# A change to a kernel

A Trainium2 kernel in raw Bass. Each change is traced through the code before it is run; then its result is given, and at the end why.

## The inputs

From the reference program:

~~~python
D_MODEL = 1024
BATCH = 1
SEQ = 512
DEPTH = 1
DEC_BATCH = 8
DEC_SEQ = 4
PAST_LEN = 256
PAGE_SIZE = 128
GDN_HEADS = 8
GDN_HEAD_DIM = 64
GDN_WIDTH = GDN_HEADS * GDN_HEAD_DIM
CONV_WIDTH = 4
CONV_DIM = 3 * GDN_WIDTH
GDN_CHUNK = 64
FOX_HEADS = 8
FOX_HEAD_DIM = 64
FOX_WIDTH = FOX_HEADS * FOX_HEAD_DIM
Q_BLOCK = 128
N_EXPERTS = 64
N_GROUPS = 8
TOPK_GROUPS = 4
TOP_K = 8
EXPERT_FF = 256
SHARED_FF = 256
ROUTED_SCALE = 2.5
DEEPNORM_ALPHA = (2.0 * DEPTH) ** 0.25
DEEPNORM_BETA = (8.0 * DEPTH) ** -0.25
LN_EPS = 1e-5
RMS_EPS = 1e-6
IN_SIZES = (CONV_DIM, GDN_WIDTH, GDN_HEADS, GDN_HEADS, FOX_WIDTH, FOX_WIDTH, FOX_WIDTH, FOX_HEADS, D_MODEL, D_MODEL)
N_IN = sum(IN_SIZES)
kernel_name = 'hybrid_gdn_fox_moe_deepnorm_adaln_step'
~~~

The reference program's inputs, by name, type and shape:

~~~text
x_prompt: float32 [1, 512, 1024]
x_sample: float32 [8, 4, 1024]
c_prompt: float32 [1, 1024]
c_sample: float32 [8, 1024]
cache_k: float32 [1, 20, 128, 8, 64]
cache_v: float32 [1, 20, 128, 8, 64]
cache_logf: float32 [1, 20, 128, 8]
state_ssm: float32 [1, 8, 8, 64, 64]
state_conv: float32 [1, 8, 3, 1536]
page_table: int32 [8, 2]
w_ada: float32 [1, 1024, 6144]
b_ada: float32 [1, 6144]
w_in: float32 [1, 1024, 5656]
conv_w: float32 [1, 4, 1536]
gdn_a_log: float32 [1, 8]
gdn_dt_bias: float32 [1, 8]
gdn_norm_g: float32 [1, 64]
fox_f_bias: float32 [1, 8]
w_branch_a: float32 [1, 512, 1024]
w_branch_b: float32 [1, 512, 1024]
w_out: float32 [1, 1024, 1024]
ln1_g: float32 [1, 1024]
ln1_b: float32 [1, 1024]
w_router: float32 [1, 1024, 64]
router_bias: float32 [1, 64]
w_gate: float32 [1, 64, 1024, 256]
w_up: float32 [1, 64, 1024, 256]
w_down: float32 [1, 64, 256, 1024]
ws_gate: float32 [1, 1024, 256]
ws_up: float32 [1, 1024, 256]
ws_down: float32 [1, 256, 1024]
ln2_g: float32 [1, 1024]
ln2_b: float32 [1, 1024]
~~~

## The kernel

This version passes the check below. Parts that the changes do not touch are left out, as marked.

~~~python
import numpy as np
import concourse.bass as bass
from concourse import mybir
F32 = mybir.dt.float32
I32 = mybir.dt.int32
U32 = mybir.dt.uint32
ALU = mybir.AluOpType
ACT = mybir.ActivationFunctionType
AX = mybir.AxisListType
P = 128
D = 1024
KD = D // P
# ... lines 13 to 24 left out
E, GRP, TOPG, TOPK = 64, 8, 4, 8
# ... lines 26 to 45 left out
UNITS, LOADS = [], []
# ... lines 47 to 50 left out
for blk in range(4):
    heavy, wide, three = iter(range(2)), iter(range(3)), iter(range(3))
    for kind in ("TNXPWTWXPTWN" if blk == 0 else ("XPTWNWTXPTWN", "XPTWTWNXPTW")[blk % 2]):
        n = len(LOADS)
        if kind == "X":
            r = 4 * next(heavy) + blk
            LOADS.append(r)
            UNITS.append((r, segments(P, (n, P))))
        elif kind == "P":
            LOADS.append(WIDE + r)
            UNITS.append((WIDE + r, segments(64, (n - 1, 64), (n, 64))))
        elif kind == "W":
            LOADS.append(HEAVY + 4 * next(wide) + blk)
            UNITS.append((LOADS[-1], segments(P, (n, P))))
        elif kind == "T":
            i = 4 * next(three) + blk
            LOADS += [THREE + i, SMALL + i]
            UNITS.append((THREE + i, segments(QUAD, (n, 96), (n + 1, QUAD))))
        else:
            i = next(pairs)
            LOADS += [PAIRED + i, PAIRED + 6 + i]
# ... lines 72 to 77 left out
        self.sem, self.n = nc.alloc_semaphore(name), 0
        Tick.live.append(self)
    def inc(self, ins, by=1):
        ins.then_inc(self.sem, by)
        self.n += by
        return self.n
# ... lines 84 to 87 left out
def build(nc, A, O):
    Tick.live.clear()
    sb = nc.alloc_sbuf_tensor("arena", [P, 53200], F32)
# ... lines 91 to 135 left out
    R = const(CW * DS)
# ... lines 137 to 638 left out
    def load_pages(sp, b):
        for g in range(NPG):
            page = sp.value_load(A["page_table"][b:b + 1, g:g + 1], min_val=0, max_val=NPHYS - 1)
# ... lines 642 to 645 left out
    with nc.Block() as block:
# ... lines 647 to 703 left out
        def _(sp):
# ... lines 705 to 716 left out
            for b in range(DB):
                for g in range(NPG):
                    page = sp.value_load(A["page_table"][b:b + 1, g:g + 1], min_val=0, max_val=NPHYS - 1)
# ... lines 720 to 1167 left out
    S = at(T2 + 6656, CW, HD)
# ... lines 1169 to 1570 left out
            for b in range(DB):
                so_back.inc(pool.dma_start(qkv_tm[DS * b:DS * b + DS, PT, 0:W].rearrange("p (h d) -> p h d", h=H),
                                           scr_o[b].rearrange("h t d -> t h d")), 16)
            pool.wait_ge(um_in.sem, 16 * NB * PT)
            for r, cols in halves_of:
                state_out.inc(pool.dma_start(out[:, :, cols], sS[r]), 16)
            pool.wait_ge(state_out.sem, 32)
            branch_in[1].inc(pool.dma_start(wbb, A["w_branch_b"][0].rearrange("(k p) n -> p k n", p=P)), 16)
    wo = at(T1 + 6912, KD, 512), at(0, KD, 512)
    x_back = Tick(nc, "x_loaded_again")
    wo_in = [Tick(nc, f"out_weights_loaded{i}") for i in range(2)]
    kept += [x_back, *wo_in]
    sqt = at(T2 + 512, W)
    on = [at(T2 + 1700 + 512 * i, W) for i in range(2)]
    ro_sum, ro_root, on_done, onT_mm, onT_sb = (Tick(nc, n) for n in (
        "out_squares_summed", "out_norms_rooted", "gated_out_done", "gated_outT_in_psum", "gated_outT_copied"))
    with nc.Block() as block:
        @block.vector
        def _(dve):
            step = chained(dve, vch)
            hd = lambda v: v.rearrange("p (h d) -> p h d", h=H)
            dve.wait_ge(so_back.sem, so_back.n)
            for t in (PT - 1, PT):
                x = qkv_tm[:, t, 0:W]
                step(nc.vector.tensor_tensor(sqt, x, x, ALU.mult))
                step(nc.vector.tensor_reduce(ro[:, t, :], hd(sqt), AX.X, ALU.add))
            done(ro_sum, nc.vector.tensor_scalar(ro, ro, 1.0 / HD, RMS_EPS, ALU.mult, ALU.add))
            dve.wait_ge(ro_root.sem, 1)
            step(nc.vector.reciprocal(ro, ro))
            for t in range(NT):
                if t >= 2:
                    dve.wait_ge(onT_mm.sem, t - 1)
                o = on[t % 2]
                step(nc.vector.tensor_tensor(hd(o), hd(qkv_tm[:, t, 0:W]), ro[:, t, :].unsqueeze(2).to_broadcast([P, H, HD]), ALU.mult))
                done(on_done, nc.vector.tensor_tensor(o, o, z_tm[:, t, :], ALU.mult))
        @block.tensor
        def _(pe):
            for t in range(NT):
                n = TOKS[t]
                if t == 0:
                    pe.wait_ge(branch_in[1].sem, 16)
                    yb_mm.inc(feature_major(wbb, 0, oTb, bank[4:6], CW))
                    yb_mm.inc(feature_major(wbb, 1, oTb, bank[6:8], CW))
                pe.wait_ge(on_done.sem, t + 1)
                if t >= 2:
                    pe.wait_ge(onT_sb.sem, t - 1)
                for cc in range(CW):
                    mm = nc.tensor.transpose(bank[t % 2][:, cc * n:(cc + 1) * n], on[t % 2][0:n, cc * P:(cc + 1) * P], ident[0:n, 0:n])
                onT_mm.inc(mm)
            keep_warm(bank[3][:, 0:P], 6)
        @block.scalar
        def _(act):
            act.wait_ge(ro_sum.sem, 1)
            ro_root.inc(nc.scalar.activation(ro, ro, ACT.Sqrt))
            for t in range(NT):
                n = TOKS[t]
                act.wait_ge(onT_mm.sem, t + 1)
                onT_sb.inc(nc.scalar.copy(oTa[:, :, t * P:t * P + n], bank[t % 2][:, 0:CW * n].rearrange("p (c n) -> p c n", c=CW)))
        @block.sync
        def _(sp):
            branch_in[0].inc(sp.dma_start(wba, A["w_branch_a"][0].rearrange("(k p) n -> p k n", p=P)), 16)
            x_back.inc(sp.dma_start(x_tm[:, 0:PT, :], A["x_prompt"][0].rearrange("(t p) d -> p t d", p=P)), 16)
            x_back.inc(sp.dma_start(x_tm[0:NS_TOK, PT, :], A["x_sample"].rearrange("b t d -> (b t) d")), 16)
            wo_in[0].inc(sp.dma_start(wo[0], wo_v[:, :, 0:512]), 16)
            sp.wait_ge(stored.sem, stored.n)
    next_phases()
    mod_g, mod_b = at(SLOT, 2, D), at(SLOT + 2 * D, 2, D)
    lng1, lnb1, mod_t = at(X0 + 9472, D), at(X0 + 10496, D), at(T1 + 4096, D)
    b_sc, b_sh = at(T1 + 5120, D), at(T1 + 11008, D)
    wr, rb, iotaE = at(X0 + 15872 + 4 * P, KD, E), at(X0 + 15872 + P, E), at(X0 + 15872 + P + E, E)
    d0 = X0 + 15872 + 9 * P
    dnext = [d0]
    def scratch(*dims, p=P, dt=None):
        v = at(dnext[0], *dims, p=p, dt=dt)
        dnext[0] += int(np.prod(dims))
        assert dnext[0] <= T2
        return v
    cycU = scratch(P, p=NS_TOK)
    gates = scratch(NT, 8)
    selm, key, scr5 = (scratch(NT, E) for i in range(3))
    a8, idxf, sk, wsum, junk = scratch(NT, 8), scratch(NT, 8), scratch(NT, 8), scratch(NT), scratch(E)
    idx8 = scratch(NT, 8, dt=U32)
    sig = scratch(NT, E)
    iotap, caps = scratch(1), scratch(1, p=E)
    assert dnext[0] <= DN_SLOT[4]
    tokval, ltg, ebase = scratch(NT, 8), scratch(8, 8), scratch(E)
    filler = at(dnext[0], E * LC // P)
    sbias, msk = (scratch(NT, E) for i in range(2))
    m8, eqm, gt8 = (scratch(NT, 8, 8) for i in range(3))
    gsc, rank8, v8 = (scratch(NT, 8) for i in range(3))
    adi, base = scratch(NT, 8, dt=U32), scratch(E)
    m1s, m2s, ent = scratch(OVER, p=E), scratch(OVER, p=E), scratch(2, p=E)
    nsort, keyp, rank = scratch(2, p=E), scratch(1, p=E), scratch(1, p=E)
    by_rank, excess, over, sums = scratch(2, p=E), scratch(1, p=E), scratch(1, p=E), scratch(2, p=E)
    order_i = scratch(1, p=E, dt=I32)
    order_row = scratch(E, p=1, dt=I32)
    tab_f, tab_i, count_i = scratch(2, p=OVER), scratch(2, p=OVER, dt=I32), scratch(1, p=E, dt=I32)
    keyf, cmp_, hot = (at(X0 + 15616 + E * i, E, p=E) for i in range(3))
    h2_d = nc.dram_tensor("h2_rows", (TOK, D), F32).ap()
    y_d = nc.dram_tensor("expert_rows", (TOK * TOPK, D), F32).ap()
    list_d = nc.dram_tensor("expert_lists", (E, LC), F32).ap()
    list_rows = list_d.rearrange("e (c o) -> (e c) o", o=1)
    order_d = nc.dram_tensor("expert_by_rank", (E, 1), I32).ap()
    over_d = nc.dram_tensor("overflow_table", (OVER, 2), I32).ap()
    count_d = nc.dram_tensor("overflow_count", (1, 1), I32).ap()
    fill_done, side_store, r_load, m_load = (Tick(nc, n) for n in ("fillers_done", "fillers_stored", "router_loaded", "mod_rows_loaded"))
    tokval_made, mod_ready = Tick(nc, "token_values_made"), Tick(nc, "mod_rows_ready")
    def load_mod(eng, dst, i, tick):
        cols = slice(D * i, D * i + D)
        tick.inc(eng.dma_start(dst[:, 0, :], mod_d[0:1, cols].broadcast_to([P, D])), 16)
        for t in range(DS):
            tick.inc(eng.dma_start(dst[t:NS_TOK:DS, 1, :], mod_d[1:DB + 1, cols]), 16)
    mT = at(T2, KD, TOK)
    ta, tb = (at(T2 + 4352 + TOK * i, TOK) for i in range(2))
    NG = 2
    sg = [at(T2 + 4352 + 2 * TOK * (1 + i), 2, TOK) for i in range(NG)]
    gate_in = [Tick(nc, f"gate_logits_loaded{i}") for i in range(NG)]
    sg_done, ta_done, tb_done = (Tick(nc, n) for n in ("gates_sigmoid", "branch_a_gated", "branch_b_gated"))
    with nc.Block() as block:
        @block.tensor
        def _(pe):
            pe.wait_ge(branch_in[0].sem, 16)
            for m in range(KD):
                for w, tick, free, rhs, b0 in ((wba, ya_mm, ta_done, oTa, 0), (wbb, yb_mm, tb_done, oTb, 4)):
                    if w is wbb and m < 2:
                        continue
                    b = b0 + 2 * (m % 2)
                    if m >= 2:
                        pe.wait_ge(free.sem, m - 1)
                    tick.inc(feature_major(w, m, rhs, bank[b:b + 2], CW))
        @block.gpsimd
        def _(pool):
            step = chained(pool, gch)
            fl = dict(allow_small_or_imprecise_dtypes=True)
            fill_done.inc(pool.memset(filler, float(FILL)))
            step(pool.memset(at(T2 + 7616, END - T2 - 7616), 0.0))
            step(pool.iota(iotaE, pattern=[[1, E]], base=0, channel_multiplier=0, **fl))
            step(pool.iota(iotap, pattern=[[1, 1]], base=0, channel_multiplier=1, **fl))
            step(pool.iota(ebase, pattern=[[LC, E]], base=1, channel_multiplier=0, **fl))
            step(pool.iota(tokval[:, 0:PT, :], pattern=[[P * TOPK, PT], [1, TOPK]], base=0, channel_multiplier=TOPK, **fl))
            step(pool.iota(tokval[:, PT, :], pattern=[[1, TOPK]], base=SEQ * TOPK, channel_multiplier=TOPK, **fl))
            step(pool.memset(ltg, 1.0))
            step(pool.affine_select(out=ltg, in_=ltg, compare_op=ALU.is_ge, fill=0.0, base=-1, pattern=[[1, 8], [-1, 8]], channel_multiplier=0))
            step(pool.memset(cycU, 1.0))
            c4 = cycU.rearrange("p (q i) -> p q i", q=4)
            step(pool.affine_select(out=c4, in_=c4, compare_op=ALU.is_ge, fill=0.0, base=-1, pattern=[[0, 4], [1, QUAD]], channel_multiplier=-1))
            for rows, cap in ((E, 32.0), (SMALL, 64.0), (WIDE, 96.0), (THREE, 128.0), (HEAVY, 192.0)):
                step(pool.memset(caps[0:rows], cap))
        @block.sync
        def _(sp):
            for m in range(KD):
                if m >= NG:
                    sp.wait_ge(tb_done.sem, m - NG + 1)
                gate_in[m % NG].inc(sp.dma_start(sg[m % NG], gate_d[m].rearrange("w p n -> p w n")), 16)
                if m == 1:
                    load_mod(sp, mod_g, 2, m_load)
                    load_mod(sp, mod_b, 1, m_load)
                    wo_in[1].inc(sp.dma_start(wo[1], wo_v[:, :, 512:1024]), 16)
        @block.scalar
        def _(act):
            step = chained(act, ach)
            m_load.inc(act.dma_start(lng1, A["ln1_g"].broadcast_to([P, D])), 16)
            m_load.inc(act.dma_start(lnb1, A["ln1_b"].broadcast_to([P, D])), 16)
            m_load.inc(act.dma_start(b_sc, A["b_ada"][0:1, 4 * D:5 * D].broadcast_to([P, D])), 16)
            m_load.inc(act.dma_start(b_sh, A["b_ada"][0:1, 3 * D:4 * D].broadcast_to([P, D])), 16)
            r_load.inc(act.dma_start(wr, A["w_router"][0].rearrange("(p k) n -> p k n", p=P)), 16)
            r_load.inc(act.dma_start(rb, A["router_bias"].broadcast_to([P, E])), 16)
            act.wait_ge(fill_done.sem, 1)
            side_store.inc(act.dma_start(list_d.rearrange("e (b c) -> (e b) c", b=P // E), filler), 16)
            for m in range(KD):
                act.wait_ge(gate_in[m % NG].sem, 16 * (m // NG + 1))
                sg_done.inc(nc.scalar.activation(sg[m % NG], sg[m % NG], ACT.Sigmoid))
        @block.vector
        def _(dve):
            step = chained(dve, vch)
            def later_modulation(step_of):
                i, part = divmod(step_of, 3)
                n = (P, NS_TOK)[i]
                if part == 0:
                    if i == 0:
                        dve.wait_ge(m_load.sem, m_load.n)
                    step(nc.vector.tensor_tensor(mod_g[0:n, i], mod_g[0:n, i], b_sc[0:n], ALU.add))
                    step(nc.vector.tensor_tensor(mod_b[0:n, i], mod_b[0:n, i], b_sh[0:n], ALU.add))
                elif part == 1:
                    step(nc.vector.scalar_tensor_tensor(mod_t[0:n], mod_g[0:n, i], 1.0, lnb1[0:n], ALU.add, ALU.mult))
                    step(nc.vector.tensor_tensor(mod_b[0:n, i], mod_b[0:n, i], mod_t[0:n], ALU.add))
                else:
                    done(mod_ready, nc.vector.scalar_tensor_tensor(mod_g[0:n, i], mod_g[0:n, i], 1.0, lng1[0:n], ALU.add, ALU.mult))
            def sample_token_values():
                dve.wait_ge(gch.sem, gch.n)
                for q in range(1, 4):
                    rows = tokval[QUAD * q:QUAD * q + QUAD, PT, :]
                    tokval_made.inc(nc.vector.tensor_scalar(rows, rows, float(2 * q - QUAD * TOPK * q), None, ALU.add))
            for m in range(KD - 1):
                dve.wait_ge(sg_done.sem, m + 1)
                for i, (y, out, b0, tick) in enumerate(((ya_mm, ta, 0, ta_done), (yb_mm, tb, 4, tb_done))):
                    dve.wait_ge(y.sem, m + 1)
                    b = b0 + 2 * (m % 2)
                    g = sg[m % NG][:, i, :]
                    step(nc.vector.tensor_tensor(out[:, 0:HALF], bank[b][:, 0:HALF], g[:, 0:HALF], ALU.mult))
                    done(tick, nc.vector.tensor_tensor(out[:, HALF:TOK], bank[b + 1][:, 0:HALF], g[:, HALF:TOK], ALU.mult))
                step(nc.vector.tensor_tensor(mT[:, m, :], ta, tb, ALU.add))
                if 1 <= m <= 6:
                    later_modulation(m - 1)
            sample_token_values()
            dve.wait_ge(sg_done.sem, KD)
    gtb, lng, lnb = at(X0 + 13568, 2, D), at(X0 + 11520, D), at(X0 + 12544, D)
    gt2b = at(X0 + 9472, 2, D)
    h2, res = at(T2 + 4352, D), at(T2 + 5376, D)
    hT_s = at(T1, KD, P)
    UP_BANK = [6, 0, 1, 6, 0]
    LG_BANK = [4, 5, 4, 5, 7]
    DOWN_BANKS = [(2, 3), (0, 1), (5, 6)]
    TWO = [(slice(64 * i, 64 * i + QUAD), slice(256 * i, 256 * i + 256)) for i in range(2)]
    shS, shT = [at(a, FF) for a in (T2 + 6400, T2 + 6656, T2 + 256, T2 + 512, T2 + 768)], at(T2 + 6912, 2, P)
    shD, stat = at(T2 + 7168, 512), at(T2 + 7680, 16)
    WS0 = END - 6144
    ws = at(2 * SLOT, 2, KD, FF), at(WS0, 2, D)
    assert T2 + 1024 <= WS0 and WS0 + 2 * D <= T2 + 4352
    b_gt, b_gt2, gt_ready = at(T2 + 4352, D), at(T2 + 6400, D), Tick(nc, "gate_rows_ready")
    gtb_load, gt2_load, ln_load = Tick(nc, "gate_rows_loaded"), Tick(nc, "gate2_rows_loaded"), Tick(nc, "ln_params_loaded")
    wo_mm, wo_read, var_done, root_done, x1_done = (Tick(nc, n) for n in (
        "out_projection", "out_projection_read", "variance_done", "deviation_done", "x1_done"))
    h2_done, h2T_mm, h2T_sb, lg_mm, sig_done = (Tick(nc, n) for n in (
        "h2_done", "h2T_in_psum", "h2T_copied", "logits", "scores_sigmoid"))
    mT_last = Tick(nc, "last_group_gated")
    h2_store, shw = Tick(nc, "h2_stored"), Tick(nc, "shared_loaded")
    def gate_up_slot(n):
        return at(GU_SLOT[n % RG], 2, KD, FF)
    def down_slot(n):
        return at(DN_SLOT[n % RD], 2, D)
    def load_expert(sp, n, e, gu, dn):
        both = gate_up_slot(n)
        for name, dst, tick in (("w_gate", both[:, 0], gu), ("w_up", both[:, 1], gu), ("w_down", down_slot(n), dn)):
            if name == "w_gate" and n >= RG:
                sp.wait_ge(gu_mm.sem, LAST_UNIT[n - RG] + 1)
            if name == "w_down" and n >= RD:
                sp.wait_ge(d_mm.sem, LAST_UNIT[n - RD] + 1)
# ... lines 1809 to 1815 stand in the diff
        step(nc.vector.tensor_scalar(floor_f, floor_f, 8388608.0, None, ALU.add))
        step(nc.vector.tensor_scalar(floor_f, floor_f, 8388608.0, None, ALU.subtract))
        step(nc.vector.tensor_copy(from_rows, floor_f))
        return nc.vector.tensor_copy(to_rows, slots_f)
    ranked = at(X0 + 12800, LC, p=E)
    twice, quad = at(X0 + 13568, 2, 64, p=E), at(X0 + 13696, 4, QUAD, p=E)
    units_f, floor_f = at(T2, NU), at(T2 + NU, NU)
    to_rows, from_rows = at(T2 + 2 * NU, NU, dt=U32), at(T2 + 3 * NU, NU, dt=U32)
    Xg = [at(X0 + 6144 + D * i, D) for i in range(3)] + [at(X0 + 5120, D)]
    XT = [at(X0 + 11520 + D * i, KD, P) for i in range(2)]
    Yb = [at(X0 + 13568, D), at(X0 + 14592, D), at(WS0, D), at(WS0 + D, D)]
    hid = [at(WS0 + 2 * D + FF * i, FF) for i in range(2)]
    hidT = [at(WS0 + 2 * D + 512 + FF * i, 2, P) for i in range(2)]
    lng2, lnb2 = at(WS0 + 3 * D, D), at(WS0 + 4 * D, D)
    ov_f, ov_floor = at(T2 + 4 * NU, 1), at(T2 + 4 * NU + 1, 1)
    ov_to, ov_from = at(T2 + 4 * NU + 2, 1, dt=U32), at(T2 + 4 * NU + 3, 1, dt=U32)
    SHARED_BESIDE = {0: (("hiddenT", 3), ("low", 3)), 1: (("high", 3), ("hiddenT", 4)), 2: (("low", 4), ("high", 4))}
    sd_low, s_low = Tick(nc, "shared_down_low"), Tick(nc, "shared_folded_low")
    NPE = 6
    halves = lambda off: (at(off, 4, D), at(off + 4 * D, 4, D))
    rows8 = [halves(8 * D * i) for i in range(3)] + [(at(X0 + 5120, 4, D), at(X0 + 11520, 4, D))]
    acc = [at(T2, D), at(T2 + D, D)]
    diag = [at(d0 + 512 + P * i, P) for i in range(2 * NPE)]
    st2 = [at(d0 + 512 + 2 * P * NPE + 16 * i, 16) for i in range(2)]
    TAIL = [PT, 0, 1, 2, 3]
    rows_s = at(T2 + 2 * D, 2, D)
    assert T2 + 4 * D <= WS0 + 3 * D
    assert DN_SLOT[4] + 2048 <= T2 and T2 + 2 * D <= WS0 + 3 * D and max(GU_SLOT) + SLOT <= X0
    gl = [Tick(nc, f"gate_up_loaded{i}") for i in range(RG)]
    dl = [Tick(nc, f"down_loaded{i}") for i in range(RD)]
    sel_done, pos_mm, pos_rd, addr_done = (Tick(nc, n) for n in ("choice_done", "positions", "positions_read", "addresses_done"))
    tot_done, cnt_mm, hot_done, sort_mm, over_done, cum_mm, row_done, tab_mm, tab_done, order_done = (Tick(nc, n) for n in (
        "totals_done", "counts", "rank_one_hot", "sorted_experts", "overflow_units", "overflow_sums", "overflow_rows", "table_product",
        "table_done", "order_done"))
    su_mm, s_silu, s_hid, sT_mm, sT_sb, sd_mm, s_fold, gates_done = (Tick(nc, n) for n in (
        "shared_up", "shared_silu", "shared_hidden", "shared_hiddenT_in_psum", "shared_hiddenT_copied", "shared_down", "shared_folded",
        "gates_done"))
    scat, tab_out, ord_out, lists_in = (Tick(nc, n) for n in ("entries_scattered", "table_stored", "order_stored", "lists_gathered"))
    dup_done, unit_mm, unit_done = (Tick(nc, n) for n in ("lists_doubled", "unit_rows_in_psum", "unit_rows_done"))
    g_ld = [Tick(nc, f"tokens_gathered{i}") for i in range(RX)]
    y_out = [Tick(nc, f"rows_scattered{i}") for i in range(RY)]
    xt_v, gu_mm, silu_d, a_done, at_mm, at_sb2, d_mm, y_a, y_v = (Tick(nc, n) for n in (
        "xT_made", "gate_up_product", "silu_done", "hidden_done", "hiddenT_in_psum",
        "hiddenT_copied", "down_product", "y_copied_low", "y_copied_high"))
    l2_load, all_rows = Tick(nc, "ln2_loaded"), Tick(nc, "all_rows_written")
    ov_w, ov_l, ov_g, ov_out, ov_turn, pool_turn = (Tick(nc, n) for n in (
        "late_weights", "late_rows", "late_tokens", "late_scattered", "late_turn", "late_pool_turn"))
    ov_c1, ov_c2, ov_c3, ov_c4, ov_idx = (Tick(nc, n) for n in ("late_floor", "late_rounded_up", "late_rounded", "late_from", "late_rows_ready"))
    ov_xt, ov_xa, ov_xv, ov_gu, ov_s, ov_h, ov_ht, ov_hs, ov_d, ov_ya, ov_yv = (Tick(nc, n) for n in (
        "late_xT_in_psum", "late_xT_low", "late_xT_high", "late_gate_up", "late_silu", "late_hidden", "late_hiddenT_in_psum",
        "late_hiddenT", "late_down", "late_y_low", "late_y_high"))
    after_late = {n: Tick(nc, f"late_units_passed_{n}") for n in ("sp", "pe", "act", "dve", "pool")}
    y_ld = [[Tick(nc, f"expert_rows_loaded{t}_{h}") for h in range(2)] for t in range(NT)]
    diag_done, sum_mm, sum_rd, var2, root2, y_done = (Tick(nc, n) for n in (
        "gate_diagonals", "rows_summed", "sum_read", "variance2_done", "deviation2_done", "y_done"))
    def gather_rows(into, rows):
        return nc.gpsimd.indirect_dma_start(out=into, out_offset=None, in_=h2_d, in_offset=bass.IndirectOffsetOnAxis(ap=rows, axis=0),
                                            bounds_check=TOK - 1, oob_is_err=False)
    def scatter_rows(rows, of):
        return nc.gpsimd.indirect_dma_start(out=y_d, out_offset=bass.IndirectOffsetOnAxis(ap=rows, axis=0), in_=of, in_offset=None,
                                            bounds_check=TOK * TOPK - 1, oob_is_err=False)
    def transpose_rows(half, of):
        for k in range(4):
            kk = 4 * half + k
            mm = nc.tensor.transpose(bank[half][:, k * P:(k + 1) * P], of[:, kk * P:(kk + 1) * P], ident)
        return mm
    def gate_up(out, x, parts):
        for k in range(KD):
            for rows, n in parts:
                mm = nc.tensor.matmul(out[rows].rearrange("p (a n) -> p a n", a=2), x[:, k, rows], gate_up_slot(n)[:, :, k, :],
                                      start=k == 0, stop=k == KD - 1)
        return mm
    def down_half(out, half, h, parts):
        for k in range(2):
            for rows, n in parts:
                mm = nc.tensor.matmul(out[rows, :], h[:, k, rows], down_slot(n)[:, k, 512 * half:512 * half + 512], start=k == 0, stop=k == 1)
        return mm
    one = [(slice(0, P), 0)]
    def late_units(eng, name, unit):
        eng.wait_ge(tab_out.sem, 32)
        n = eng.value_load(count_d, min_val=0, max_val=OVER)
        with eng.If(n > 0):
            with eng.Fori(0, OVER) as i:
                with eng.If(n > i):
                    unit(i)
            eng.sem_inc(after_late[name].sem, 1)
        eng.sem_inc(after_late[name].sem, 1)
    with nc.Block() as block:
        @block.sync
        def _(sp):
            def load_shared(dst, name):
                shw.inc(sp.dma_start(dst, A[name][0].rearrange("(p k) n -> p k n", p=P)), 16)
            load_shared(ws[0][:, 0], "ws_gate")
            load_shared(ws[0][:, 1], "ws_up")
            for t in range(NT):
                sp.wait_ge(h2_done.sem, t + 1)
                h2_store.inc(sp.dma_start(h2_d[P * t:P * t + TOKS[t], :], h2[0:TOKS[t]]), 16)
# ... lines 1913 to 1920 stand in the diff
            sp.wait_ge(su_mm.sem, NT)
            load_by_rank(sp, 3)
            sp.wait_ge(tab_out.sem, 32)
            sp.wait_ge(unit_done.sem, 1)
            for n in range(4, E):
                load_by_rank(sp, n)
            def late(i):
                e = sp.value_load(over_d[bass.ds(i, 1), 0:1], min_val=0, max_val=E - 1)
                row = sp.value_load(over_d[bass.ds(i, 1), 1:2], min_val=0, max_val=E * LC - P)
                sp.wait_ge(ov_turn.sem, i + 1)
                load_expert(sp, 0, e, ov_w, ov_w)
                sp.dma_start(ov_f, list_rows[bass.ds(row, P), :]).then_inc(ov_l.sem, 16)
            late_units(sp, "sp", late)
            sp.wait_ge(all_rows.sem, 1)
            for t in TAIL:
                n = TOKS[t]
                if t == PT:
                    src = y_d[SEQ * TOPK:TOK * TOPK, :].rearrange("(i q c) d -> q i (c d)", q=4, c=2)
                    for q in range(4):
                        y_ld[t][0].inc(sp.dma_start(rows_s[QUAD * q:QUAD * q + QUAD].rearrange("p c d -> p (c d)"), src[q]), 16)
                    continue
                src = y_d[P * t * TOPK:(P * t + n) * TOPK, :].rearrange("(p k) d -> p k d", k=TOPK)
                for h in range(2):
                    y_ld[t][h].inc(sp.dma_start(rows8[t][h][0:n], src[:, 4 * h:4 * h + 4, :]), 16)
            for i, t in enumerate(TAIL):
                sp.wait_ge(y_done.sem, i + 1)
                out = A["y_prompt"][0, P * t:P * t + P, :] if t < PT else A["y_sample"].rearrange("b t d -> (b t) d")
                stored.inc(sp.dma_start(out, x_tm[0:TOKS[t], t, :]), 16)
            sp.wait_ge(stored.sem, stored.n)
        @block.tensor
        def _(pe):
            def out_rows(t, *halves):
                for half in halves:
                    pe.wait_ge(wo_read.sem, 2 * (t - 1) + half + 1)
                    if t < PT:
                        wo_mm.inc(token_major(bank[half].ap(), t, mT, wo[half], slice(0, 512)))
                        continue
                    for k in range(KD):
                        for rows, cols in TWO:
                            mm = nc.tensor.matmul(bank[half][rows, 0:256], mT[:, k, SEQ:TOK], wo[half][:, k, cols], start=k == 0, stop=k == KD - 1)
                    wo_mm.inc(mm)
            def h2_transposes(t):
                n = TOKS[t]
                pe.wait_ge(h2_done.sem, t + 1)
                for half in range(2):
                    if t:
                        pe.wait_ge(h2T_sb.sem, 2 * (t - 1) + half + 1)
                    for k in range(4):
                        kk = 4 * half + k
                        mm = nc.tensor.transpose(bank[2 + half][:, k * n:(k + 1) * n], h2[0:n, kk * P:(kk + 1) * P], ident[0:n, 0:n])
                    h2T_mm.inc(mm)
            def logits(t):
                pe.wait_ge(h2T_sb.sem, 2 * t + 2)
                if t == 0:
                    pe.wait_ge(r_load.sem, 32)
                if LG_BANK[t] in LG_BANK[:t]:
                    pe.wait_ge(pos_rd.sem, t - 1)
                out = bank[LG_BANK[t]]
                lg_mm.inc(token_major(out[:, 0:E], t, hT, wr, slice(0, E)) if t < PT else token_major(out[:, 0:E], 0, hT_s, wr, slice(0, E)))
            def place(t):
                pe.wait_ge(sel_done.sem, t + 1)
                k = TOKS[t]
                out = bank[LG_BANK[t]]
                nc.tensor.matmul(out[:, E:2 * E], strictU if t < PT else cycU, selm[0:k, t, :], start=True, stop=True)
                pos_mm.inc(nc.tensor.matmul(out[:, 2 * E:3 * E], ones[0:k, :], selm[0:k, t, :], start=True, stop=True))
            def up(t, a=0, b=KD):
                n = TOKS[t]
                if a == 0:
                    if t == 0:
                        pe.wait_ge(shw.sem, 32)
                    if t == 1:
                        pe.wait_ge(wo_read.sem, 2 * NT)
                    if t >= 3:
                        pe.wait_ge(s_hid.sem, t - 2)
                    pe.wait_ge(h2T_sb.sem, 2 * t + 2)
                out = bank[UP_BANK[t]]
                for k in range(a, b):
                    for i in range(2) if t == PT else ():
                        mm = nc.tensor.matmul(out[TWO[i][0], 0:FF], hT_s[:, k, 0:n], ws[0][:, i, k, :], start=k == 0, stop=k == KD - 1)
                    if t < PT:
# ... lines 2001 to 2355 left out
        def _(dve):
# ... lines 2357 to 2451 left out
            def rank_experts():
                ids, e = iotaE[0:E], iotap[0:E]
# ... lines 2454 to 2462 left out
            def order_and_excess():
                dve.wait_ge(sort_mm.sem, 1)
                done(order_done, nc.vector.tensor_copy(order_row, bank[5][0:1, 320:384]))
# ... lines 2466 to 2468 left out
                step(TT(excess, by_rank[:, 1:2], caps, ALU.subtract))
# ... lines 2470 to 2473 left out
            def overflow_rows():
# ... lines 2475 to 2482 left out
                step(STT(ent[:, 1:2], by_rank[:, 0:1], float(LC), caps, ALU.mult, ALU.add))
                done(row_done, STT(ent[:, 1:2], sums[:, 0:1], -float(P), ent[:, 1:2], ALU.mult, ALU.add))
                done(tab_done, nc.vector.tensor_copy(count_i, sums[:, 1:2]))
            def overflow_table():
                dve.wait_ge(tab_mm.sem, 1)
                step(nc.vector.tensor_copy(tab_f, bank[7][0:OVER, 268:270]))
                step(STT(tab_f[:, 1:2], iotap[0:OVER], float(P), tab_f[:, 1:2], ALU.mult, ALU.add))
# ... lines 2490 to 2680 left out
~~~

## The check

Each version is built for the chip and then run in the instruction-level simulator with its race detector on. The run must end, and the outputs must be finite and agree with the reference within bounds. A version can fail by a data race, a semaphore race, a deadlock, NaN or inf, wrong values, a read of memory that it has not written, or a refusal by the build. The simulator fills memory that was never written with NaN and refuses most reads of bytes that still belong to an earlier tile.

## Change 1, to the kernel above

~~~diff
--- before.py
+++ after.py
@@ -1809,7 +1809,7 @@
             src = A[name][0, bass.ds(e, 1)].rearrange("a r n -> (a r) n")
             sp.dma_start(dst, src.rearrange("(p k) n -> p k n", p=P)).then_inc(tick.sem, 16)
     def load_by_rank(sp, n):
-        e = sp.value_load(order_d[LOADS[n]:LOADS[n] + 1, :], min_val=0, max_val=E - 1)
+        e = sp.value_load(order_row[:, LOADS[n]:LOADS[n] + 1], min_val=0, max_val=E - 1)
         load_expert(sp, n, e, gl[n % RG], dl[n % RD])
     def row_indices(step, slots_f, floor_f, to_rows, from_rows):
         step(nc.vector.tensor_scalar(floor_f, slots_f, 1.0 / TOPK, -0.4375, ALU.mult, ALU.add))
@@ -1913,8 +1913,6 @@
             sp.wait_ge(wo_mm.sem, 2 * NT)
             load_shared(ws[1], "ws_down")
             sp.wait_ge(order_done.sem, 1)
-            ord_out.inc(sp.dma_start(order_d.rearrange("e o -> o e"), order_row), 16)
-            sp.wait_ge(ord_out.sem, 16)
             load_by_rank(sp, 0)
             load_by_rank(sp, 1)
             load_by_rank(sp, 2)
~~~

### Trace

1. The diff, hunk by hunk.
 - Hunk 1, `load_by_rank`: the index is loaded from SBUF tile `order_row` (partition 0, one I32, column `LOADS[n]`) and no longer from DRAM `order_d`.
 - Hunk 2, sync queue: the DMA `order_row` -> `order_d` and `sp.wait_ge(ord_out.sem, 16)` go. `order_done` >= 1 stays.

2. First read. `order_row` is written by `done(order_done, nc.vector.tensor_copy(order_row, bank[5][0:1, 320:384]))`, 64 int32 values on partition 0. Sync waits for `order_done.sem` >= 1 before `load_by_rank(sp, 0)`. The increment is on the producing instruction, so n = 0 to 3 read completed bytes. Shape [1,1], 4-byte aligned; column `LOADS[n]` under 64 is what the old row slice also needed. The other printed `value_load` calls use DRAM sources; the Trainium skill does not say that a sequencer may not read SBUF.

3. The removed wait ordered only the DRAM round trip. With the reads of `order_d` gone, nothing printed needs it; users of `ord_out` in omitted lines cannot be checked.

4. How long must `order_row` now live? Previously it was dead once `ord_out` reached 16. Now it must survive until `load_by_rank(sp, 63)`. Question: does anything overwrite it in that time?

5. Its address, in words. `d0 = X0 + 17024`. Up to `caps`: 128 + 40 + 960 + 120 + 5 + 64 + 40 + 320 + 2 = 1679. There stands `assert dnext[0] <= DN_SLOT[4]`, so only the tiles before this point are guarded against down slot 4. After it: 40 + 64 + 64 = 168; `sbias, msk` 640; `m8, eqm, gt8` 960; 120; `adi, base` 104, giving 1992. Then 2·OVER + 2, 4, 6, and `order_i` 1. `order_row` spans d0 + 3684 + 2·OVER to d0 + 3748 + 2·OVER, with only 5 words of table and count tiles after it, ending at d0 + 3753 + 2·OVER <= T2.

6. Where is X0? `rows8` takes words 0 to 24576 and another piece at X0 + 5120, while `x_tm` (5 x 1024) is kept for the end; X0 as the base of `x_tm` is inferred, giving X0 >= 24576. `stat` at T2 + 7680 with 16 words must fit 53200, so T2 <= 45504. With X0 = 24576, d0 = 41600 and the scratch end is 45353 + 2·OVER, at most 151 words below that bound.

7. Where is down slot 4? It starts at or above d0 + 1679 = 43279, and `DN_SLOT[4] + 2048 <= T2` gives at most 43456. It ends between 45327 and 45504. `order_row` starts at 45284 + 2·OVER. If the slot ends at T2, it covers `order_row` whole, since the scratch end is also at or below T2. The lowest placement would miss it only for OVER of 22 or more. The exact value of `DN_SLOT[4]` is in omitted lines.

8. The waits before n = 4 bear on this: `sp.wait_ge(tab_out.sem, 32)` holds that load until the table and count have been stored, from tiles immediately after `order_row`. This fits a slot that reuses that end of scratch.

9. Run the loop. n = 4: `value_load` reads `order_row`, then `load_expert` issues `w_down` into `down_slot(4)`, 2048 words on each of 128 partitions, partition 0 included, where RD exceeds 4. The DMA increments `dl[4]`; sync does not wait for it. n = 5: `value_load` reads `order_row[:, LOADS[5]]`. Issue order does not order a DMA's completion, by the Trainium skill's DMA page; only the full completion semaphore does. The read and the landing weights are therefore unordered. A middle trip such as n = 30 reads float weight bits as an expert number, outside 0 to 63. n = 63 is the same.

10. Could a later wait close it? `load_expert` waits on `gu_mm` and `d_mm` for slot reuse. Those come after the value load of their own n, and they protect the slots and not `order_row`. Even where they prove that the weights landed, the list has already been destroyed.

11. Weighing. The first load group is safe. From n = 5 the index read meets the unfinished DMA into down slot 4, on the layout that the bounds make likely. The race comes before any bad index takes effect. The remaining doubt is the exact slot address. Forecast: a data race on `order_row`; corrupted expert numbers would be the later symptom.

Verdict before the run: it fails with a data race (chance of passing: 14 in 100).

### Result

The version failed with a data race.

~~~text
RaceCondition: Single-core race (core 0)
READ(arena) without proper synchronization with prior op WRITE(arena) that updates down_loaded4 to 16, but this READ only waited on down_loaded4 >= 0. The prior op is SDMA packets on HWDGE queue of SP (qSPDynamicHW) engines 0,1,2,3,4,5,6,7,8,9,10,11,12,13,14,15 (#240 on engine 0).
Prior Instruction I-7458 :  SP DMACopy out=[dt.float32@arena_set+43424:[[53200, 128], [1, 2048]], R64[SP_bcreg0_lo:SP_bcreg0_hi]] in=[dt.float32@in_w_down_set:R[SP_tmp_7454][[2048, 128], [1, 2048]], R64[SP_bcreg0_lo:SP_bcreg0_hi]] queue=qSPDynamicHW mode=Copy oob_is_err=True cce_op=AluOpType.bypass single_packet=False ant_dge_precooked=True  update:S[down_loaded4]+=16
Current Instruction I-7460 :  SP TensorLoad out=[R[SP_tmp_load_arena_7459]] in=[dt.int32@arena_set+45388:[[53200, 1], [1, 1]]] 
~~~

## Trying a fix

Step 9 found it: I-7458 writes `down_slot(4)`, 2048 words from 43424 to 45472, while I-7460 reads `order_row` word 45388, having waited for `down_loaded4` >= 0 only. The list needs words outside every weight slot; `cycU`'s first 64, idle after `place`, serve.

~~~diff
--- before.py
+++ after.py
@@ -1664,5 +1664,5 @@
     by_rank, excess, over, sums = scratch(2, p=E), scratch(1, p=E), scratch(1, p=E), scratch(2, p=E)
     order_i = scratch(1, p=E, dt=I32)
-    order_row = scratch(E, p=1, dt=I32)
+    order_row = at(d0, E, p=1, dt=I32)
     tab_f, tab_i, count_i = scratch(2, p=OVER), scratch(2, p=OVER, dt=I32), scratch(1, p=E, dt=I32)
     keyf, cmp_, hot = (at(X0 + 15616 + E * i, E, p=E) for i in range(3))
~~~

`order_row` now lies at d0, below slot 4 and below `diag` at d0 + 512. The last `cycU` product precedes the counts, the sort and thus the write after `sort_mm`. Scratch shrinks by 64 words, and the table tiles behind it stay guarded by `tab_out`. The remaining risks are a late user of `cycU`, another slot over d0, or a forgotten user of `ord_out` in left-out lines; success is likelier. Chance of passing: 82 in 100.

The patched version passed the check.

The run confirms that the 64 words at d0 serve until the last index load under the check; the patched version was not run on a chip. The patch cures the fault, adds no wait and keeps the direct SBUF read. Its cost is that `order_row` now shares words with `cycU`. That `cycU` is "idle after `place`" was a guess about the left-out lines, as was the place of the counts and the sort after it.

## Why change 1 failed

The race report rests on the rule that a DMA's full completion semaphore shows that its data has landed, as the Trainium skill's DMA page states; issue order on one queue does not. A wait for `down_loaded4` before the read would order the two, but the read would then return weights: the fault is that change 1 still reads `order_row` after `w_down` of n = 4 has been sent over its words.

Before the change, `sp.wait_ge(ord_out.sem, 16)` made the copy in `order_d` complete before any ranked expert load, and every index read used DRAM. The words of `order_row` could then be reused.

On a chip. The failing version would be harmed too: once the weights land, expert numbers from n = 5 on are weight bits (not run).

The trace in hindsight. The forecast was right. Steps 7 and 9 decided it: slot 4 over `order_row`, and n = 5 as the first unordered read. The sums 1679, 1992 and 3684 + 2·OVER recount correctly. The message puts the slot's start inside the computed 43279 to 43456. As `LOADS[5]` is 0 to 63, `order_row` started between 45325 and 45388 and was covered whole. Steps 6 and 7 rested on an inferred X0 and the unseen value of `DN_SLOT[4]`. The result also settles the doubt in step 2: the build accepts an SBUF source for `value_load`. The patched version, which also lacks the copy to `order_d`, settles step 3 as far as the check reaches: nothing left out needed `ord_out`.

To carry over. When a change reads an on-chip tile directly in place of a copy made elsewhere, extend the tile's lifetime to the last read and compare its addresses with every buffer filled in between. A layout assert on a running scratch offset guards only what was allocated before it.
